# A change to a kernel

A Trainium2 kernel in raw Bass. Each change is traced through the code before it is run; then its result is given, and at the end why.

## The inputs

From the reference program:

~~~python
D_MODEL = 1024
BATCH = 1
SEQ = 256
DEPTH = 2
HALF = D_MODEL // 2
HGRN_HEADS = 4
HGRN_DIM = HALF // HGRN_HEADS
HGRN_CHUNK = 64
FOX_HEADS = 8
FOX_DIM = HALF // FOX_HEADS
LRU_WIDTH = HALF
LRU_BLOCKS = 8
LRU_BLOCK_DIM = LRU_WIDTH // LRU_BLOCKS
LRU_C = 8.0
CONV_WIDTH = 4
SB_HEADS = 8
SB_DIM = HALF // SB_HEADS
Q_BLOCK = 128
D_FF = -(-8 * D_MODEL // (3 * 256)) * 256
N_EVEN = (DEPTH + 1) // 2
N_ODD = DEPTH // 2
ALPHA = (2 * DEPTH) ** 0.25
BETA = (8 * DEPTH) ** -0.25
EVEN_IN = 7 * HALF + FOX_HEADS
ODD_IN = 2 * LRU_WIDTH + 3 * HALF
EPS = 1e-5
N_EVEN_2 = (DEPTH + 1) // 2
N_ODD_2 = DEPTH // 2
EPS_2 = 1e-6
NEG = -1e30
TINY = 1e-30
D_FF_2 = 2816
NUM_BUCKETS = 32
MAX_DISTANCE = 2048
N_BIAS_COLS = 16
MLA_HEADS = 8
MLA_Q_RANK = 256
MLA_KV_RANK = 128
MLA_NOPE = 64
MLA_ROPE = 32
MLA_V = 64
MLA_QK_DIM = MLA_NOPE + MLA_ROPE
ROPE_THETA = 10000.0
DIL_PATTERNS = ((128, 1), (512, 4), (2048, 16))
DIL_HEADS_PER_GROUP = 4
DIL_HEAD_DIM = 64
DIL_BIAS_COL0 = 0
def setup_inputs(seed=0):
    out = dict(first_inputs(seed))
    for name, value in second_inputs(seed + 1).items():
        if name != "x":
            out[name + "_2"] = value
    return out
def setup_inputs(seed=0):
    import zlib
    import numpy as np
    out = dict(_drawn_inputs(seed))
    spreads = {}
    factors = {'ev_fox_bf': 64.0,
     'hgrn_lb': 5.408,
     'ev_hgrn_norm_g': 8.0,
     'od_conv_b': 3.952,
     'od_gate_a_b': 8.0,
     'od_gate_x_b': 8.0,
     'mla_q_a_norm_2': 7.171,
     'mla_kv_a_norm_2': 4.145,
     'mla_q_norm_2': 6.943,
     'mla_k_norm_2': 7.062,
     'dil_q_norm_2': 8.0,
     'dil_k_norm_2': 8.0,
     'swa_q_norm_2': 8.0,
     'swa_k_norm_2': 8.0,
     'swa_sinks_2': 200.0,
     'nsa_q_norm_2': 8.0,
     'nsa_k_norm_2': 8.0,
     'nsa_cmp_pos_2': 3.539,
     'ffn2_norm_2': 3.333}
    for name, (base, spread) in spreads.items():
        noise = np.random.default_rng([zlib.crc32(name.encode()), seed]).standard_normal(out[name].shape)
        drawn = base * np.exp(spread * noise) if base else spread * noise
        out[name] = __import__('jax').numpy.asarray(drawn.astype(out[name].dtype))
    for name, factor in factors.items():
        out[name] = (out[name] * factor).astype(out[name].dtype)
    return out
~~~

## The kernel

This version passes the check below. Parts that the changes do not touch are left out, as marked.

~~~python
from contextlib import ExitStack
from dataclasses import dataclass
import numpy as np
import concourse.bass as bass
from concourse import mybir
F32 = mybir.dt.float32
F32R = mybir.dt.float32r
ALU = mybir.AluOpType
ACT = mybir.ActivationFunctionType
AX = mybir.AxisListType
P = 128
S = 256
TT = S // P
D = 1024
KD = D // P
HALF = D // 2
NH = HALF // P
D_FF = 2816
FT = D_FF // P
ALPHA = 4 ** 0.25
EPS_LN = 1e-5
EPS_RMS = 1e-6
NEG = -1e30
FLT_MAX = 3.0e38
SLOTS = 4
# ... lines 26 to 33 left out
HD = 64
MLA_H, MLA_NOPE, MLA_ROPE = 8, 64, 32
MLA_QK = MLA_NOPE + MLA_ROPE
N_CMP, CMP_STRIDE, CMP_LEN = 15, 16, 32
class Mark:
    def __init__(self, nc, name):
        self.sem = nc.alloc_semaphore(name)
        self.at = 0
    def after(self, n):
        return self.sem, self.at + n
    def passed(self, n):
        self.at += n
# ... lines 46 to 53 left out
class Steps:
    def __init__(self, nc, name):
        self.sem = nc.alloc_semaphore(name)
        self.n = 0
    def done(self, eng, ins):
        self.n += 1
        ins.then_inc(self.sem, 1)
        eng.wait_ge(self.sem, self.n)
# ... lines 62 to 66 left out
class Core:
    def __init__(self, nc, w, out):
        self.nc, self.w, self.out = nc, w, out
        sb = nc.alloc_sbuf_tensor
        self.ident = sb("ident", [P, P], F32)
        self.ones = sb("ones", [P, S], F32)
        self.causal = sb("causal", [P, S], F32)
# ... lines 74 to 77 left out
        self.act_hi, self.act_lo = self.act_both[:, :, 0, :], self.act_both[:, :, 1, :]
# ... lines 79 to 83 left out
        self.spare = sb("gains_and_squares", [P, 3, D], F32)
# ... lines 85 to 90 left out
        self.bias_dram = nc.dram_tensor("bias_rows_dram", (28, 3 * P), F32).ap()
        self.ps = nc.alloc_psum_tensor("banks", [P, 8, BANK], F32)
        self.diag = sb("diag_rrms", [P, TT, P], F32)
        self.eps = sb("eps", [P, 2], F32)
        self.fox_bias = sb("fox_bias", [8, 1], F32)
        self.loaded = Mark(nc, "loaded")
        self.x_loaded = Mark(nc, "x_loaded")
        self.params_loaded = Mark(nc, "params_loaded")
# ... lines 99 to 102 left out
        self.split_ready = Mark(nc, "split_ready")
        self.acc_done = Mark(nc, "acc_done")
        self.rows_ready = Mark(nc, "rows_ready")
        self.consts_ready = Mark(nc, "consts_ready")
# ... lines 107 to 119 left out
        self.product_copied = Mark(nc, "product_copied")
# ... lines 121 to 130 left out
        self.flipped = Mark(nc, "flipped")
        self.flip_copied = Mark(nc, "flip_copied")
# ... lines 133 to 137 left out
        self.act_b = Mark(nc, "act_b")
# ... lines 139 to 148 left out
        self.mix_ready = Mark(nc, "mix_ready")
        self.fox_ready = Mark(nc, "fox_ready")
# ... lines 151 to 157 left out
        self.part_used = nc.alloc_semaphore("part_used")
# ... lines 159 to 163 left out
        self.parts, self.part0, self.next_hi, self.next_lo = [], {}, 0, 0
# ... lines 165 to 167 left out
    def plan_weights(self):
# ... lines 169 to 179 left out
        def columns(name, mat, k, width, order=None):
            self.first[name], self.part0[name] = len(self.items), len(self.parts)
            for b in order or range(-(-width // BANK)):
# ... lines 183 to 187 left out
                src = mat[:, c:c + n].rearrange("(k p) n -> p k n", p=P)
# ... lines 189 to 249 left out
        _, k, w = self.parts[n].raw.shape
        return self.ring_hi[self.parts[n].slot][:, 0:k * w].rearrange("p (k n) -> p k n", k=k)
    def lo(self, n):
        _, k, w = self.parts[n].raw.shape
        return self.ring_lo[self.parts[n].slot][:, 0:k * w].rearrange("p (k n) -> p k n", k=k)
    def split_hi(self, act, until):
        for n in range(self.next_hi, until):
# ... lines 257 to 261 left out
            if part.last_in_slot >= 0:
                act.wait_ge(self.part_used, part.last_in_slot + 1)
            act.activation(self.hi(n), part.raw, ACT.Copy).then_inc(self.part_hi, 1)
        self.next_hi = max(self.next_hi, until)
    def split_lo(self, dve, until):
        for n in range(self.next_lo, until):
            part = self.parts[n]
            dve.wait_ge(self.part_hi, n + 1)
            dve.tensor_tensor(self.lo(n), part.raw, self.hi(n).bitcast(F32), ALU.subtract).then_inc(self.part_split, 1)
# ... lines 271 to 277 left out
    def load_weights(self, sp, until):
        while self.issued < min(until, len(self.items)):
            j = self.issued
            if j >= SLOTS:
                sp.wait_ge(self.weights_used, j - SLOTS + 1)
            for g, (dst, src) in enumerate(self.items[j]):
                sp.dma_start(dst, src).then_inc(self.weights_in[j % SLOTS] if j else self.first_in[g], 16)
            self.issued += 1
# ... lines 286 to 296 left out
GAIN_AT = {name: i for i, name in enumerate(HEAD_GAINS)}
LN_AT = {"ln_g": len(HEAD_GAINS), "ln_b": len(HEAD_GAINS) + 4 * KD}
N_ROWS2 = LN_AT["ln_b"] + 4 * KD
def flat_rows(ap):
    s = ap.shape
    if len(s) == 1:
        return ap.rearrange("(r c) -> r c", c=P)
    if len(s) == 2:
        return ap.rearrange("a (r c) -> (a r) c", c=P)
# ... lines 306 to 359 stand in the diff
    loads.append((k.small[:], w["const_small"]))
    for i, name in enumerate(HEAD_GAINS):
        src = w["nsa_k_norm_2"][0, int(name[-1]):int(name[-1]) + 1, :] if name.startswith("nsa_k") else w[name]
        loads += [(rows2[i:i + 1, half * HD:half * HD + HD], src) for half in range(2)]
    loads.append((k.fox_bias[:], w["ev_fox_bf"].rearrange("a h -> h a")))
    for name, row in LN_AT.items():
        loads.append((rows2[row:row + 4 * KD, :], flat_rows(w[name])))
    rb = w["rel_bias_2"]
    loads += [(table, w["const_bias_tables"]), (rel[0:32, 0:12], rb[:, 0:12]), (rel[0:32, 12:20], rb[:, 0:8]),
              (rel[0:32, 20:28], rb[:, 8:16]), (rel[32:32 + MASK_SETS, :], w["const_bias_sets"])]
    return loads
def parameter_columns(k, pe, rows, rows2, table, rel, bias):
    pe.wait_ge(*k.params_loaded.after(0))
    pe.transpose(k.ps[:, 4, 0:N_ROWS], rows[0:N_ROWS, :], k.ident[0:N_ROWS, 0:N_ROWS])
    pe.transpose(k.ps[:, 5, 0:N_ROWS2], rows2[0:N_ROWS2, :], k.ident[0:N_ROWS2, 0:N_ROWS2])
    pe.matmul(k.ps[0:BIAS_HEADS, 6, 0:3 * P], rel, table, start=True, stop=True).then_inc(k.pe_c.sem, 1)
def copy_parameters(k, dve, bias):
    dve.wait_ge(*k.pe_c.after(1))
    dve.tensor_copy(bias, k.ps[0:BIAS_HEADS, 6, 0:3 * P]).then_inc(k.dve_c.sem, 1)
# ... lines 379 to 381 left out
    for _ in range(n):
        pe.matmul(k.ps[:, bank, 0:S], k.ones[:, 0:P], k.ones[:], start=True, stop=True)
def load_gains(k, block, layer_norm, gains, free=()):
    k.gains = gains
    @block.sync
    def _(sp):
        i, j = layer_norm
        if k.finished.at:
            sp.wait_ge(*k.finished.after(0))
        for mark in free:
            sp.wait_ge(*mark)
        for n, name in enumerate(("ln_g", "ln_b")):
            row = k.w[name][i, j:j + 1, :]
            sp.dma_start(gains[:, n], row.to_broadcast([P, D])).then_inc(k.gains_loaded.sem, 16)
    k.gains_loaded.passed(32)
def norm(k, block, residual, layer_norm=None, rms=None, rows=False):
    ps, x, st = k.ps, k.x, k.st
# ... lines 399 to 406 left out
    banks = (2, 3, 6, 7)
# ... lines 408 to 512 left out
    def _(pe):
        for t in (1, 0):
# ... lines 515 to 520 left out
            for m, q in enumerate((0, 4, 1, 5, 2, 6, 3, 7)):
                c = S * (q // 4) + P * t
                ins = pe.transpose(ps[:, banks[q % 4], c:c + P], x[:, t, P * q:P * q + P], k.ident[:])
                if m % 2 and t == 0:
                    ins.then_inc(k.flipped.sem, 1)
# ... lines 526 to 531 left out
    ready = [k.split_ready.after(q + 1) for q in range(KD)]
# ... lines 533 to 542 left out
        ins = dve.tensor_tensor(k.x[:, t], k.x[:, t], k.gb[:, op], (ALU.mult, ALU.add)[op])
# ... lines 544 to 551 left out
    def _(dve):
        for t in (1, 0):
            acc = k.ps[:, 2 * t:2 * t + 2, :].rearrange("p b n -> p (b n)")
            dve.wait_ge(*k.acc[t])
            dve.scalar_tensor_tensor(out=k.x[:, t], in0=acc, scalar=scale[:, t:t + 1], in1=k.x[:, t],
                                     op0=ALU.mult, op1=ALU.add).then_inc(k.normed_ready.sem, 1)
    @block.sync
    def _(sp):
        for t in (1, 0):
            sp.wait_ge(*k.normed_ready.after(2 - t))
            sp.dma_start(k.out[0, P * t:P * t + P, :], k.x[:, t]).then_inc(k.stored.sem, 16)
        sp.wait_ge(*k.stored.after(16 * TT))
    k.normed_ready.passed(TT)
    k.stored.passed(16 * TT)
def split_products(pe, out, left, right, start, stop, **more):
    pe.matmul(out, left[0], right[0], start=start, stop=False, **more)
# ... lines 568 to 579 stand in the diff
    if late:
        load_gains(k, block, enter["layer_norm"], k.gb)
    done = [0]
    for kind, dst, width in pieces:
# ... lines 584 to 587 left out
    def _(act):
        def copy_results(i):
            kind, dst, width = pieces[i]
            for n in range(done[i + 1] - done[i]):
                if n == 0:
                    act.wait_ge(k.part_used, n0 + per * (i + 1))
# ... lines 594 to 598 left out
                else:
                    rows, tiles = min(P, width), -(-min(S, width) // P)
                    act.activation(dst(n), ps[0:rows, bank(i, n), 0:S * tiles].rearrange("p (m s) -> p m s", m=tiles),
                                   ACT.Copy, scale=factors[i] if factors else 1.0).then_inc(k.product_copied.sem, 1)
        for i in range(len(pieces)):
            for g in range(per):
                k.split_hi(act, n0 + per * i + g + 1)
                if g == per - 1 and i:
                    copy_results(i - 1)
                if side:
# ... lines 609 to 614 stand in the diff
    def _(dve):
        for m in range(per * len(pieces)):
            k.split_lo(dve, n0 + m + 1)
            if late and m in finish_at:
                finish_norm(k, dve, finish_at.index(m))
# ... lines 620 to 625 stand in the diff
            if i >= 2:
                pe.wait_ge(*k.product_copied.after(done[i - 1]))
            for g in range(per):
                n = n0 + per * i + g
                wh, wl = k.hi(n), k.lo(n)
                pe.wait_ge(k.part_split, n + 1)
                for e in range(2):
                    q = 2 * g + e
                    start, stop = q == 0, q == kt - 1
                    if i == 0 and ready:
                        pe.wait_ge(*ready[q])
# ... lines 637 to 648 left out
                ins.then_inc(k.part_used, 1)
# ... lines 650 to 652 left out
    def _(sp):
        for dst, src in loads:
            sp.dma_start(dst, src).then_inc(k.params_loaded.sem, 16)
        k.load_weights(sp, first + len(pieces) + SLOTS)
    k.product_copied.passed(done[-1])
    k.finished.passed(late)
class OutProduct:
    def __init__(self, k, name, kt):
        self.k, self.kt = k, kt
        self.first, self.n0 = k.first[name], k.part0[name]
        self.parts = kt
        self.n1 = self.n0 + kt
# ... lines 665 to 689 left out
        def _(sp):
            k.load_weights(sp, self.first + 2 + SLOTS)
# ... lines 692 to 696 left out
    def _(act):
        k.split_hi(act, out.n1 + 2)
    @block.vector
    def _(dve):
        k.split_lo(dve, out.n1 + 2)
    @block.tensor
    def _(pe):
        for m in range(out.parts - 2):
            out.part(pe, m)
        out.last_parts(pe)
    out.weights(block)
def feed_forward(k, block, name, enter, gains=None, ahead=RING, then="sqrt_and_others"):
    ps, nc = k.ps, k.nc
    first, n0 = k.first[name], k.part0[name]
    n1 = n0 + 2 * FT
# ... lines 712 to 715 left out
    ready, half_r = norm(k, block, **enter)
# ... lines 717 to 721 left out
    with ExitStack() as ctx:
        def sb(part, shape, dt):
            return ctx.enter_context(nc.sbuf_tensor(f"{name}_{part}", shape, dt))
# ... lines 725 to 933 left out
def softmax_attention(k, softmaxes, first_tile, base=None, fill=(0, 0, 0)):
    nc, ps = k.nc, k.ps
    M, G = len(softmaxes), len(softmaxes[0]["units"])
# ... lines 937 to 940 left out
    base = base or (lambda p: None)
# ... lines 942 to 945 left out
    with ExitStack() as ctx:
        def sb(name, shape):
            return ctx.enter_context(nc.sbuf_tensor(f"att{k.uid()}_{name}", shape, F32))
        spare = k.spare[:].rearrange("p r n -> p (r n)")
# ... lines 950 to 952 left out
        nmax_u, rows = sb("nmax_u", [P, M, TT, G]), sb("rows", [P, M, TT, G])
        nmax, den, fac, esink = (sb(n, [P, M, TT]) for n in ("nmax", "den", "fac", "esink"))
        block = ctx.enter_context(nc.Block())
# ... lines 956 to 1068 left out
        def _(pool):
            for m in range(M):
                pool.wait_ge(*k.dve_a.after(m + 1))
                if m >= DIAGS:
                    pool.wait_ge(*k.probs_flipped.after(G * (m - DIAGS + 1)))
                pool.tensor_tensor(diag[:, m % DIAGS], bc(k.ident[:], 1, TT), bc(fac[:, m, :], 2, P), ALU.mult)\
                    .then_inc(k.pool_a.sem, 1)
        @block.scalar
        def _(act):
            def exponentials(m):
# ... lines 1079 to 1083 left out
                for u in range(G):
# ... lines 1085 to 1087 left out
                    for t in range(TT):
                        a, b = blocks[t]
                        ins = act.activation(probs[:, n % DEPTH, a:b], logits[:, n % DEPTH, a:b], ACT.Exp,
                                             bias=top[:, t:t + 1], scale=-1.0, accum_out=rows[:, m, t, u:u + 1])
# ... lines 1092 to 1107 left out
class Attention:
    def __init__(self, k, ctx, pairs, first_tile, base=None, banks=(4, 5, 6, 7), started=(), values_in=None):
        self.k, self.pairs, self.first_tile = k, pairs, first_tile
        self.base = base or (lambda tile: None)
        self.banks, self.started, self.values_in = banks, started, values_in
# ... lines 1113 to 1118 left out
        M, G = self.M, self.G
        def sb(name, shape):
            return ctx.enter_context(k.nc.sbuf_tensor(f"att{k.uid()}_{name}", shape, F32))
        self.probs = sb("probs", [P, self.DEPTH, 3 * P])
        self.probs_T = k.spare[:].rearrange("p r n -> p (r n)").rearrange("p (r j n) -> p r j n", r=self.RING_T, j=2)
        self.nmax_u, self.rows = sb("nmax_u", [P, M, 2, TT, G]), sb("rows", [P, M, 2, TT, G])
# ... lines 1125 to 1134 left out
    def mixed(self, tile):
# ... lines 1136 to 1203 left out
    def vector(self, dve, i):
# ... lines 1205 to 1231 left out
        def factors(m):
# ... lines 1233 to 1310 left out
    def passed(self):
        k, duos, M = self.k, self.duos, self.M
        for mark, n in ((k.scores_ready, duos), (k.heads_ready, duos), (k.logits_ready, 2 * duos),
                        (k.probs_flipped, 2 * duos), (k.pool_a, 2 * duos), (k.probs_T_ready, duos), (k.act_a, duos),
                        (k.probs_ready, M), (k.dve_a, M), (k.dve_b, sum(not self.plain(m) for m in range(M)))):
            mark.passed(n)
        tiles = self.pairs[-1]["tile"] + 1
        k.act_b.passed(tiles)
        k.heads_done.passed(tiles)
def attend(k, block, att, out=None, parts_at=None, split_at=None, other_tiles=None):
    def tile_waits(pe, m):
        for tile in (m // 2 * 2, m // 2 * 2 + 1):
            if tile >= att.first_tile and tile - att.first_tile <= att.pairs[-1]["tile"]:
                pe.wait_ge(*k.heads_done.after(tile - att.first_tile + 1))
# ... lines 1325 to 1327 left out
    def _(pool):
        att.scale(pool)
    @block.tensor
    def _(pe):
        for i in range(att.steps):
            att.tensor(pe, i)
            for m in (parts_at or {}).get(i, ()):
                tile_waits(pe, m)
                out.part(pe, m)
        if out:
            tile_waits(pe, out.parts - 1)
            out.last_parts(pe)
    @block.vector
    def _(dve):
        for i in range(att.steps):
            att.vector(dve, i)
            if i in (split_at or {}):
                k.split_lo(dve, out.n0 + split_at[i])
    @block.scalar
    def _(act):
        for i in range(att.steps):
            att.scalar(act, i)
            if i in (split_at or {}):
                k.split_hi(act, out.n0 + split_at[i])
    att.passed()
# ... lines 1353 to 1357 left out
class Hgrn:
    DIFF = {10: 0, 11: 1, 13: 2, 14: 3, 16: 4, 17: 5, 19: 6, 20: 7}
    EXP = {11: 0, 12: 1, 14: 2, 15: 3, 17: 4, 18: 5, 20: 6, 21: 7}
# ... lines 1361 to 1369 stand in the diff
        self.B = k.xn[:, 1, :].rearrange("p (h s) -> p h s", h=H)
        self.X = sb("levels", [P, self.BUFS, H * S])
        self.sT = sb("scores_T", [P, H, 3, P])
        self.lbs, self.lb, self.oml, self.top, self.tot = (
            k.spare[:, 2, c:c + n] for c, n in ((128, 12), (140, 4), (144, 4), (148, 4), (152, 4)))
        self.ng = k.spare[:, 2, 0:P]
        self.o2, self.sil = (k.spare[:, i, :].rearrange("p (t n) -> p t n", t=TT) for i in range(2))
# ... lines 1377 to 1379 left out
        self.mixed = k.xn[:, :, 0:HALF]
    def heads(self, ap):
        return ap.rearrange("p t (h n) -> p (t h) n", h=self.H)
    def half(self, ap, i, second):
# ... lines 1384 to 1389 left out
    def start(self, block):
        k, w = self.k, self.k.w
        @block.sync
        def _(sp):
            sp.dma_start(self.masks, w["const_hgrn_masks"]).then_inc(k.loaded.sem, 16)
            sp.dma_start(self.ng, w["ev_hgrn_norm_g"].to_broadcast([P, P])).then_inc(k.loaded.sem, 16)
            k.load_weights(sp, SLOTS + 1)
            sp.wait_ge(*k.dve_c.after(1))
            sp.dma_start(k.bias_dram, self.params["bias"]).then_inc(k.bias_stored.sem, 16)
# ... lines 1399 to 1414 left out
    def tensor(self, pe, m):
        k, ps, H = self.k, self.k.ps, self.H
# ... lines 1417 to 1441 left out
        if m == 22:
            pe.wait_ge(*k.level_kept.after(len(LEVELS) + 1))
            for t in range(TT):
                for h in range(H):
                    for s in range(t + 1):
# ... lines 1447 to 1452 stand in the diff
            act.wait_ge(*k.dve_a.after(1))
            act.activation(self.lbs, self.lbs, ACT.Exp).then_inc(k.act_a.sem, 1)
            act.wait_ge(*k.product_copied.after(2))
            act.activation(self.key, self.z, ACT.Sigmoid, scale=-1.0).then_inc(k.act_a.sem, 1)
# ... lines 1457 to 1460 left out
        if m in self.EXP:
# ... lines 1462 to 1464 left out
            act.activation(self.half(x, i, 0), self.half(x, i, 0), ACT.Exp, scale=-1.0)
            act.activation(self.half(x, i, 1), self.half(x, i, 1), ACT.Exp).then_inc(k.level_exp.sem, 1)
# ... lines 1467 to 1470 left out
            act.wait_ge(*k.pe_b.after(1))
            act.wait_ge(*k.bias_stored.after(16))
            act.activation(self.o2, self.o, ACT.Square).then_inc(k.act_a.sem, 1)
# ... lines 1474 to 1479 stand in the diff
            copy_parameters(k, dve, self.params["bias"])
            row = k.cols[:, PARAM_AT["hgrn_lb"]:PARAM_AT["hgrn_lb"] + 12]
            k.dve.done(dve, dve.tensor_tensor(self.top, row[:, 0:4], row[:, 4:8], ALU.max))
            k.dve.done(dve, dve.tensor_tensor(self.top, self.top, row[:, 8:12], ALU.max))
            dve.tensor_tensor(self.lbs.rearrange("p (r c) -> p r c", r=3), row.rearrange("p (r c) -> p r c", r=3),
                              bc(self.top, 1, 3), ALU.subtract).then_inc(k.dve_a.sem, 1)
# ... lines 1486 to 1505 left out
        if m in self.DIFF:
# ... lines 1507 to 1511 left out
            dve.tensor_tensor(self.level(i).rearrange("p (r c) -> p r c", c=2 * c), pairs,
                              pairs[:, :, c - 1:c].to_broadcast([P, H * S // (2 * c), 2 * c]),
                              ALU.subtract).then_inc(k.level_diff.sem, 1)
# ... lines 1515 to 1531 left out
        if m == 28:
            dve.wait_ge(*k.act_a.after(6))
# ... lines 1534 to 1566 stand in the diff
                                  k.act_hi[:, n:n + 2].bitcast(F32), ALU.subtract).then_inc(k.split_ready.sem, 1)
    def passed(self):
        k, N = self.k, len(LEVELS)
        for mark, n in ((k.loaded, 32), (k.act_a, 7), (k.dve_a, 4), (k.dve_c, 1), (k.pe_b, 1), (k.pe_c, 1),
                        (k.pool_a, 1), (k.pool_b, 1), (k.level_diff, N), (k.level_exp, N), (k.level_scaled, N),
                        (k.level_made, N + 1), (k.level_kept, N + 1), (k.mix_ready, 1), (k.flipped, 2),
                        (k.flip_copied, 2)):
            mark.passed(n)
        ready = k.split_ready.after(2)
        k.split_ready.passed(2)
        return ready
def log_sigmoid_parts(k, act, dve_mark, act_mark, x, a, n):
    k.act.done(act, act.activation(a, x, ACT.Abs))
    k.act.done(act, act.activation(a, a, ACT.Exp, scale=-1.0))
    return act.activation(a, a, ACT.Ln, bias=1.0)
class Fox:
    H = 8
    def __init__(self, k, ctx, q, key, v, f, c):
        self.k, self.q, self.key, self.v, self.f, self.c = k, q, key, v, f, c
        self.one = ctx.enter_context(k.nc.sbuf_tensor("fox_one_hot", [self.H, self.H, P], F32))
        self.lf = k.r_rows[0:self.H, :]
    def start(self, block):
        k, H = self.k, self.H
        @block.gpsimd
        def _(pool):
            pool.tensor_copy(self.one[:], k.ident[0:H, 0:H].unsqueeze(2).to_broadcast([H, H, P]))\
                .then_inc(k.fox_ready.sem, 1)
# ... lines 1594 to 1600 stand in the diff
            act.preload_act_table_set("natural_log_exp_and_others")
            act.wait_ge(*k.params_loaded.after(0))
# ... lines 1603 to 1617 stand in the diff
                    v=lambda s: self.v[:, s, HD * h:HD * h + HD], bias=self.k.causal,
                    extra=(self.one[:, h, :], self.c))
class Side:
    def __init__(self, *parts):
        self.parts = parts
    def tensor(self, pe, m):
        for x in self.parts:
            x.tensor(pe, m)
    def scalar(self, act, m):
        for x in self.parts:
            x.scalar(act, m)
# ... lines 1629 to 1635 stand in the diff
        fox = Fox(k, ctx, qb, kb, vb, fb, c)
        def feature(dst):
            return "feature", lambda m: dst[:, 2 * m:2 * m + 2, :], HALF
# ... lines 1639 to 1653 stand in the diff
        k.fox_ready.passed(2)
# ... lines 1655 to 1661 stand in the diff
        self.k, self.gr, self.a, self.u, self.r, self.ig = k, gr, a, u, r, ig
        def sb(name, shape):
            return ctx.enter_context(k.nc.sbuf_tensor(f"lru_{name}", shape, F32))
        self.pad = sb("padded", [P, NH, S + 3])
        self.xc, self.th, self.g3 = (sb(n, [P, NH, S]) for n in ("xc", "th", "g3"))
        self.wa, self.wx = sb("wa", [P, NH, HD]), sb("wx", [P, NH, HD])
        self.sp8, self.sl = sb("sp8", [P, NH]), sb("sl", [P, NH])
        self.col = {n: k.cols[:, PARAM_AT[n]:PARAM_AT[n] + 4] for n in
                    ("od_conv_b", "od_gate_a_b", "od_gate_x_b", "od_lru_lambda")}
    def loads(self, block, n0):
        k, w = self.k, self.k.w
        @block.sync
        def _(sp):
            sp.wait_ge(k.part_used, n0 + 1)
            sp.dma_start(self.wa[:], w["od_gate_a_w"][0].rearrange("(t n) i j -> (n i) t j", n=2)).then_inc(k.loaded.sem, 16)
            sp.dma_start(self.wx[:], w["od_gate_x_w"][0].rearrange("(t n) i j -> (n i) t j", n=2)).then_inc(k.loaded.sem, 16)
        @block.gpsimd
        def _(pool):
            pool.wait_ge(k.part_used, n0 + 1)
            pool.memset(self.pad[:, :, 0:3], 0.0).then_inc(k.pool_a.sem, 1)
    def gate(self, n):
        return self.k.ps[:, 4 + n % 4, S * (n // 4):S * (n // 4) + S]
    def tensor(self, pe, m):
# ... lines 1685 to 1690 left out
        for n in range(4) if m == 8 else range(4, 8):
            t, mat = n // 2, (self.wx if n % 2 else self.wa)
            if n >= 4:
                pe.wait_ge(*k.act_b.after(n - 3))
            for b in range(2):
                rows = slice(HD * b, HD * b + HD)
                ins = pe.matmul(self.gate(n)[rows, :], mat[rows, t, :], self.xc[rows, t, :], start=True, stop=True)
            ins.then_inc(k.pe_a.sem, 1)
    def scalar(self, act, m):
# ... lines 1700 to 1703 left out
        if m in (12, 14):
            for n in range(4) if m == 12 else range(4, 8):
                t, which = n // 2, n % 2
                act.wait_ge(*k.pe_a.after(n + 1))
                act.activation((self.ig if which else self.r)[:, t, :], self.gate(n), ACT.Sigmoid,
                               bias=self.col["od_gate_x_b" if which else "od_gate_a_b"][:, t:t + 1])\
# ... lines 1710 to 1775 left out
    def end(self, block, read):
        k, g3 = self.k, self.g3
        @block.scalar
        def _(act):
            act.wait_ge(*read)
            act.wait_ge(*k.dve_b.after(4))
            act.activation(k.act_hi[:, 0:NH, :], g3[:], ACT.Copy).then_inc(k.act_b.sem, 1)
        @block.vector
        def _(dve):
            dve.wait_ge(*k.act_b.after(3 * NH + 4))
            dve.tensor_tensor(k.act_lo[:, 0:NH, :], g3[:], k.act_hi[:, 0:NH, :].bitcast(F32), ALU.subtract)\
               .then_inc(k.dve_b.sem, 1)
# ... lines 1788 to 1793 left out
        ready = k.dve_b.after(5)
        k.dve_b.passed(5)
        return ready
def stick_masks(k, block, minus, shut, tri, n0):
    @block.gpsimd
    def _(pool):
# ... lines 1800 to 1803 left out
        for c in (0, 2 * P):
            for buf, fill in ((minus, 0.0), (shut, NEG)):
                pool.affine_select(out=buf[:, c:c + P], in_=buf[:, c:c + P], compare_op=ALU.is_gt, fill=fill,
                                   base=0, pattern=[[1, P]], channel_multiplier=-1)
        pool.affine_select(out=tri[:], in_=tri[:], compare_op=ALU.is_ge, fill=0.0, base=0,
                           pattern=[[-1, P]], channel_multiplier=1).then_inc(k.pool_b.sem, 1)
def stick_breaking(k, block, dead, q, key, v, minus, shut, tri, out, lru_ready):
    nc, ps = k.nc, k.ps
    H = 8
# ... lines 1813 to 1820 left out
    def mixed(pair):
        return ps[:, 7, S * (pair % 2):S * (pair % 2) + S]
    @block.tensor
    def _(pe):
        def rows(h):
# ... lines 1826 to 1892 left out
    def _(dve):
# ... lines 1894 to 1907 left out
        def finish(pair):
            dve.wait_ge(*k.act_b.after(pair + 1))
            dve.tensor_tensor(k.act_lo[:, NH + pair], mixed(pair),
                              k.act_hi[:, NH + pair].bitcast(F32), ALU.subtract).then_inc(k.heads_done.sem, 1)
# ... lines 1912 to 1926 left out
def odd_layer(k, block, enter):
    with ExitStack() as ctx:
        def sb(name, shape):
            return ctx.enter_context(k.nc.sbuf_tensor(f"od_{name}", shape, F32))
# ... lines 1931 to 1933 left out
        n0 = k.part0["od_in"]
        def feature(dst, at=0):
# ... lines 1936 to 1938 left out
        product(k, block, "od_in", KD, [feature(lru.pad, 3), feature(gr), feature(qd), feature(kd),
                                        ("token", lambda t: vd[:, t, :], HALF)], enter, then=None,
                factors=[1.0, 1.0, HD ** -0.5, 1.0, 1.0], side=lru, finish_at=(13, 15))
        out = OutProduct(k, "od_out", KD)
        ready = lru.end(block, (k.part_used, out.n0))
        stick_breaking(k, block, lru.th[:].rearrange("p a b -> p (a b)"), qd, kd, vd, minus, shut, tri, out, ready)
        out.weights(block)
def new_stage(k):
    stage = ExitStack()
    k.open_ring(stage)
    return stage, stage.enter_context(k.nc.Block())
# ... lines 1950 to 1958 stand in the diff
    return stage, block
DELTA = np.arange(3 * P) - (P - 1)
MASK_SETS = 5
BIAS_HEADS = 12 + 8 + 8
def bias_tables():
# ... lines 1964 to 1968 left out
    causal = DELTA >= 0
# ... lines 1970 to 1976 left out
def small_tables():
# ... lines 1978 to 1981 left out
    end = np.arange(16) * CMP_STRIDE + CMP_LEN - 1
# ... lines 1983 to 1991 left out
def load_bias(k, eng, dst, first, n):
    eng.wait_ge(*k.bias_stored.after(16))
    src = bass.AP(k.bias_dram.tensor, first * 3 * P, [[1, P], [3 * P, n], [1, S]])
    eng.dma_start(dst, src).then_inc(k.bias_loaded.sem, 16)
# ... lines 1996 to 1998 left out
def mla(k, z):
    nc, ps, w = k.nc, k.ps, k.w
    H, QK = MLA_H, MLA_QK
    with ExitStack() as ctx:
        def sb(name, shape):
            return ctx.enter_context(nc.sbuf_tensor(f"mla_{name}", shape, F32))
        qT, kT = sb("qT", [QK, H, S]), sb("kT", [QK, H, S])
        kv = sb("kv", [P, TT, H, P])
        with ExitStack() as inner:
            def sbi(name, shape):
                return inner.enter_context(nc.sbuf_tensor(f"mla_{name}", shape, F32))
# ... lines 2010 to 2020 left out
                def _(sp):
                    sp.dma_start(gains[:, 0], w["mla_q_norm_2"].to_broadcast([P, QK])).then_inc(k.loaded.sem, 16)
                    sp.dma_start(gains[:, 1], w["mla_k_norm_2"].to_broadcast([P, QK])).then_inc(k.loaded.sem, 16)
                @block.scalar
                def _(act):
                    for t in range(TT):
                        for i, (a, b) in enumerate(lat):
                            act.activation(cn[:, t, a:b], z[:, t, a:b], ACT.Square,
                                           scale=(b - a) ** -0.5, accum_out=ss[:, 2 * t + i:2 * t + i + 1])\
                               .then_inc(k.act_a.sem, 1)
                    act.wait_ge(*k.dve_a.after(1))
                    act.activation(ss[:], ss[:], ACT.Sqrt).then_inc(k.act_a.sem, 1)
# ... lines 2033 to 2049 left out
                def _(pe):
                    keep_warm(k, pe, 10, 7)
                    pe.wait_ge(*k.dve_a.after(2))
                    for m in range(3):
                        for t in range(TT):
                            ins = pe.transpose(ps[:, m, P * t:P * t + P], cn[:, t, P * m:P * m + P], k.ident[:])
                        ins.then_inc(k.pe_a.sem, 1)
# ... lines 2057 to 2078 left out
                def _(dve):
                    for t in range(TT):
                        if t == 0:
                            dve.wait_ge(*k.pe_a.after(1))
                        else:
                            dve.wait_ge(k.weights_used, j + 1)
                        q = qk[:, 0, t].rearrange("p h d -> p (h d)")
                        dve.tensor_copy(q[:, 0:BANK], ps[:, 4 * t, :])
                        dve.tensor_copy(q[:, BANK:768], ps[:, 4 * t + 1, 0:256])
                @block.scalar
                def _(act):
                    for t in range(TT):
                        if t == 0:
                            act.wait_ge(*k.pe_a.after(1))
                        else:
                            act.wait_ge(k.weights_used, j + 1)
                        act.activation(kv[:, t], ps[:, 4 * t + 2:4 * t + 4, :].rearrange("p b (h d) -> p (b h) d", d=P),
                                       ACT.Copy)
                @block.gpsimd
                def _(pool):
                    for t in range(TT):
                        pool.tensor_copy(qk[:, 1, t, :, MLA_NOPE:QK], bc(z[:, t, 384:416], 1, H))
                @block.sync
                def _(sp):
                    k.load_weights(sp, j + 1 + SLOTS)
# ... lines 2104 to 2115 left out
            with nc.Block() as block:
                @block.gpsimd
                def _(pool):
                    k.pool.done(pool, pool.tensor_copy(qk[:, 1, :, :, 0:MLA_NOPE], kv[:, :, :, 0:MLA_NOPE]))
                    pool.sem_inc(k.pool_a.sem, 1)
                    pool.wait_ge(*k.dve_a.after(2))
                    rotary(k, pool, k.pool, 1)
                    pool.sem_inc(k.pool_a.sem, 1)
                @block.scalar
                def _(act):
# ... lines 2126 to 2130 left out
                    for n in range(2 * H // 2):
                        which, m = n // (H // 2), n % (H // 2)
                        act.wait_ge(*k.pe_a.after(n + 1))
                        dst = (kT if which else qT)[:, 2 * m:2 * m + 2, :]
# ... lines 2135 to 2177 left out
def norm_and_flip(k, name, src, n_blocks, q_blocks, dst, tiles, gates=None):
    nc, ps = k.nc, k.ps
    B = n_blocks
    with ExitStack() as ctx:
        def sb(part, shape):
            return ctx.enter_context(nc.sbuf_tensor(f"{name}_{part}", shape, F32))
# ... lines 2184 to 2294 left out
            def _(dve):
                dve.wait_ge(*k.bias_loaded.after(16))
# ... lines 2297 to 2306 left out
    z, bias = k.layer_views((TT, 2720), (12, S))
    @block.sync
    def _(sp):
        sp.wait_ge(*k.acc[0])
        load_bias(k, sp, bias[:], 0, 12)
# ... lines 2312 to 2319 left out
def compressed(k, z, zT, q_tile, gate, vblk, prT):
    nc, ps, w = k.nc, k.ps, k.w
    G, H, C, GC = 2, 8, N_CMP, 2 * N_CMP
    small = k.small
    j = k.first["cmp_w1"]
    with ExitStack() as ctx:
        def sb(name, shape):
            return ctx.enter_context(nc.sbuf_tensor(f"cmp_{name}", shape, F32))
# ... lines 2328 to 2337 left out
            def _(sp):
                sp.dma_start(w2[:], w["nsa_cmp_w2_2"][0].rearrange("a p d -> p a d")).then_inc(k.loaded.sem, 16)
                k.load_weights(sp, j + 1 + SLOTS)
# ... lines 2341 to 2462 left out
def sparse_layer(k, stage, block, enter):
    nc, w = k.nc, k.w
    assert S // 64 <= 16
    with ExitStack() as ctx:
        def sb(name, shape):
            return ctx.enter_context(nc.sbuf_tensor(f"cd_{name}", shape, F32))
        z, bias = k.layer_views([TT, 2072], [16, S])
# ... lines 2470 to 2475 left out
        def _(sp):
            sp.wait_ge(*k.acc[0])
            load_bias(k, sp, bias[:], 12, 16)
            sp.dma_start(sink[:, 0, :], w["swa_sinks_2"].to_broadcast([P, 8])).then_inc(k.bias_loaded.sem, 16)
# ... lines 2480 to 2483 left out
            def _(dve):
                dve.wait_ge(*k.bias_loaded.after(32))
                dve.tensor_scalar(sink[:, 1, :], sink[:, 0, :], -1.0, None, ALU.mult)
# ... lines 2487 to 2505 left out
        H = 8
# ... lines 2507 to 2543 left out
    stage, block = first_block(k)
# ... lines 2545 to 2560 left out
~~~

## The check

Each version is built for the chip and then run in the instruction-level simulator with its race detector on. The run must end, and the outputs must be finite and agree with the reference within bounds. A version can fail by a data race, a semaphore race, a deadlock, NaN or inf, wrong values, a read of memory that it has not written, or a refusal by the build. The simulator fills memory that was never written with NaN and refuses most reads of bytes that still belong to an earlier tile.

## Change 1, to the kernel above

~~~diff
--- before.py
+++ after.py
@@ -306,54 +306,59 @@
     if len(s) == 3:
         return ap.rearrange("a b (r c) -> (a b r) c", c=P)
     return ap.rearrange("a b (r l) c -> (a b r) (l c)", l=2)
-def begin(k, loads):
-    nc, w, ps = k.nc, k.w, k.ps
-    with nc.Block() as block:
-        @block.sync
-        def _(sp):
+def begin(k, block, loads):
+    w, ps = k.w, k.ps
+    @block.sync
+    def _(sp):
+        for t in range(TT):
+            sp.dma_start(k.x[:, t], w["x"][0, P * t:P * t + P, :]).then_inc(k.x_loaded.sem, 16)
+        half = len(loads) // 2
+        for j, group in enumerate((loads[:half], loads[half:])):
+            k.load_weights(sp, j + 1)
+            for dst, src in group:
+                sp.dma_start(dst, src).then_inc(k.params_loaded.sem, 16)
+        k.load_weights(sp, 3)
+    @block.scalar
+    def _(act):
+        for q in range(0, KD, 2):
+            act.wait_ge(*k.flipped.after(q // 2 + 1))
+            act.activation(k.act_hi[:, q:q + 2], ps[:, 4 + q // 2, :], ACT.Copy).then_inc(k.flip_copied.sem, 1)
+    @block.gpsimd
+    def _(pool):
+        k.pool.done(pool, pool.memset(k.ident[:], 0.0))
+        pool.affine_select(out=k.ident[:], in_=k.ident[:], compare_op=ALU.not_equal, fill=1.0, base=0,
+                           pattern=[[-1, P]], channel_multiplier=1).then_inc(k.consts_ready.sem, 1)
+        pool.memset(k.ones[:], 1.0)
+        k.pool.done(pool, pool.memset(k.causal[:], 0.0))
+        pool.affine_select(out=k.causal[:], in_=k.causal[:], compare_op=ALU.is_ge, fill=NEG, base=P,
+                           pattern=[[-1, S]], channel_multiplier=1).then_inc(k.consts_ready.sem, 1)
+    @block.tensor
+    def _(pe):
+        pe.wait_ge(*k.consts_ready.after(1))
+        pe.wait_ge(*k.x_loaded.after(16 * TT))
+        for q in range(KD):
             for t in range(TT):
-                sp.dma_start(k.x[:, t], w["x"][0, P * t:P * t + P, :]).then_inc(k.x_loaded.sem, 16)
-            k.load_weights(sp, 2)
-            for dst, src in loads:
-                sp.dma_start(dst, src).then_inc(k.params_loaded.sem, 16)
-            k.load_weights(sp, SLOTS)
-        @block.scalar
-        def _(act):
-            for q in range(0, KD, 2):
-                act.wait_ge(*k.flipped.after(q // 2 + 1))
-                act.activation(k.act_hi[:, q:q + 2], ps[:, 4 + q // 2, :], ACT.Copy).then_inc(k.flip_copied.sem, 1)
-        @block.gpsimd
-        def _(pool):
-            k.pool.done(pool, pool.memset(k.ident[:], 0.0))
-            pool.affine_select(out=k.ident[:], in_=k.ident[:], compare_op=ALU.not_equal, fill=1.0, base=0,
-                               pattern=[[-1, P]], channel_multiplier=1).then_inc(k.consts_ready.sem, 1)
-            pool.memset(k.ones[:], 1.0)
-            k.pool.done(pool, pool.memset(k.causal[:], 0.0))
-            pool.affine_select(out=k.causal[:], in_=k.causal[:], compare_op=ALU.is_ge, fill=NEG, base=P,
-                               pattern=[[-1, S]], channel_multiplier=1)
-        @block.tensor
-        def _(pe):
-            pe.wait_ge(*k.consts_ready.after(1))
-            pe.wait_ge(*k.x_loaded.after(16 * TT))
-            for q in range(KD):
-                for t in range(TT):
-                    c = S * (q % 2) + P * t
-                    ins = pe.transpose(ps[:, 4 + q // 2, c:c + P], k.x[:, t, P * q:P * q + P], k.ident[:])
-                if q % 2:
-                    ins.then_inc(k.flipped.sem, 1)
-        @block.vector
-        def _(dve):
-            dve.memset(k.eps[:, 0:1], EPS_LN)
-            dve.memset(k.eps[:, 1:2], EPS_RMS)
-            for q in range(0, KD, 2):
-                dve.wait_ge(*k.flip_copied.after(q // 2 + 1))
-                dve.tensor_tensor(k.act_lo[:, q:q + 2], ps[:, 4 + q // 2, :].rearrange("p (q s) -> p q s", q=2),
-                                  k.act_hi[:, q:q + 2].bitcast(F32), ALU.subtract)
+                c = S * (q % 2) + P * t
+                ins = pe.transpose(ps[:, 4 + q // 2, c:c + P], k.x[:, t, P * q:P * q + P], k.ident[:])
+            if q % 2:
+                ins.then_inc(k.flipped.sem, 1)
+    @block.vector
+    def _(dve):
+        dve.memset(k.eps[:, 0:1], EPS_LN)
+        dve.memset(k.eps[:, 1:2], EPS_RMS)
+        for q in range(0, KD, 2):
+            dve.wait_ge(*k.flip_copied.after(q // 2 + 1))
+            dve.tensor_tensor(k.act_lo[:, q:q + 2], ps[:, 4 + q // 2, :].rearrange("p (q s) -> p q s", q=2),
+                              k.act_hi[:, q:q + 2].bitcast(F32), ALU.subtract).then_inc(k.split_ready.sem, 1)
+        dve.wait_ge(*k.consts_ready.after(2))
     k.x_loaded.passed(16 * TT)
     k.params_loaded.passed(16 * len(loads))
-    k.consts_ready.passed(1)
+    k.consts_ready.passed(2)
     k.flipped.passed(KD // 2)
     k.flip_copied.passed(KD // 2)
+    ready = [k.split_ready.after(q // 2 + 1) for q in range(KD)]
+    k.split_ready.passed(KD // 2)
+    return ready
 def param_loads(k, rows, rows2, table, rel):
     w = k.w
     loads = [(rows[PARAM_AT[name]:PARAM_AT[name] + n, :], flat_rows(w[name])) for name, n in PARAM_ROWS]
@@ -568,12 +573,11 @@
     pe.matmul(out, left[0], right[1], start=False, stop=False, **more)
     return pe.matmul(out, left[1], right[0], start=False, stop=stop, **more)
 def product(k, block, name, kt, pieces, enter=None, ahead=2, then="sqrt_and_others", loads=(), scaled=False,
-            factors=None, side=None, finish_at=(11, 13)):
+            factors=None, side=None, finish_at=(11, 13), ready=None):
     ps = k.ps
     first, n0 = k.first[name], k.part0[name]
     per = kt // 2
     n1 = n0 + per * len(pieces)
-    ready = None
     if enter:
         ready, _ = norm(k, block, **enter)
     late = bool(enter) and k.unfinished
@@ -609,6 +613,8 @@
                     side.scalar(act, per * i + g)
         k.split_hi(act, n1 + ahead)
         copy_results(len(pieces) - 1)
+        if side:
+            side.scalar(act, n1 - n0)
         if then:
             act.preload_act_table_set(then)
     @block.vector
@@ -620,6 +626,8 @@
             if side:
                 side.vector(dve, m)
         k.split_lo(dve, n1 + min(ahead, 2))
+        if side:
+            side.vector(dve, n1 - n0)
     @block.tensor
     def _(pe):
         for i, (kind, dst, width) in enumerate(pieces):
@@ -1361,9 +1369,10 @@
     ROUND = {9: 0, 10: 1, 11: 2, 13: 3, 14: 4, 16: 5, 17: 6, 19: 7, 20: 8}
     KEEP = {13: 0, 14: 1, 15: 2, 17: 3, 18: 4, 20: 5, 21: 6, 23: 7, 24: 8}
     BUFS = 3
-    def __init__(self, k, ctx, q, z, v, g, key, params):
+    def __init__(self, k, ctx, q, z, v, g, key, params, read):
         self.k, self.q, self.z, self.v, self.g, self.key, self.params = k, q, z, v, g, key, params
         H = self.H = HGRN_HEADS
+        self.read = read
         def sb(name, shape):
             return ctx.enter_context(k.nc.sbuf_tensor(f"hgrn_{name}", shape, F32))
         self.masks = k.xn[:, 0, :].rearrange("p (l n) -> p l n", n=P)
@@ -1447,6 +1456,14 @@
                         ins = pe.matmul(self.o[:, t, P * h:P * h + P], self.sT[:, h, t + s, :],
                                         self.v[:, s, P * h:P * h + P], start=s == 0, stop=s == t)
             ins.then_inc(k.pe_b.sem, 1)
+        if m == 30:
+            pe.wait_ge(*k.mix_ready.after(1))
+            for n in range(NH):
+                for t in range(TT):
+                    c = S * (n % 2) + P * t
+                    ins = pe.transpose(ps[:, 4 + n // 2, c:c + P], self.mixed[:, t, P * n:P * n + P], k.ident[:])
+                if n % 2:
+                    ins.then_inc(k.flipped.sem, 1)
     def scalar(self, act, m):
         k = self.k
         if m == 8:
@@ -1474,6 +1491,12 @@
         if m == 30:
             act.wait_ge(*k.dve_a.after(4))
             act.activation(self.rms[:], self.ssq[:], ACT.Sqrt).then_inc(k.act_a.sem, 1)
+        if m == 32:
+            act.wait_ge(*self.read)
+            for n in (0, 2):
+                act.wait_ge(*k.flipped.after(n // 2 + 1))
+                act.activation(k.act_hi[:, n:n + 2], k.ps[:, 4 + n // 2, :].rearrange("p (q s) -> p q s", q=2),
+                               ACT.Copy).then_inc(k.flip_copied.sem, 1)
     def vector(self, dve, m):
         k, H, ps = self.k, self.H, self.k.ps
         if m == 7:
@@ -1534,33 +1557,13 @@
             k.dve.done(dve, dve.tensor_reduce(self.ssq[:], self.heads(self.o2), AX.X, ALU.add))
             dve.tensor_scalar(self.ssq[:], self.ssq[:], 1.0 / HGRN_DIM, EPS_LN, ALU.mult, ALU.add)\
                .then_inc(k.dve_a.sem, 1)
-    def end(self, block, read):
-        k, ps = self.k, self.k.ps
-        @block.vector
-        def _(dve):
+        if m == 31:
             dve.wait_ge(*k.act_a.after(7))
             k.dve.done(dve, dve.reciprocal(self.rms[:], self.rms[:]))
             k.dve.done(dve, dve.tensor_tensor(self.heads(self.o2), self.heads(self.o), bc(self.rms[:], 2, P), ALU.mult))
             dve.wait_ge(*k.pool_a.after(1))
             dve.tensor_tensor(self.mixed, self.o2, self.sil, ALU.mult).then_inc(k.mix_ready.sem, 1)
-        @block.tensor
-        def _(pe):
-            pe.wait_ge(*k.mix_ready.after(1))
-            for n in range(NH):
-                for t in range(TT):
-                    c = S * (n % 2) + P * t
-                    ins = pe.transpose(ps[:, 4 + n // 2, c:c + P], self.mixed[:, t, P * n:P * n + P], k.ident[:])
-                if n % 2:
-                    ins.then_inc(k.flipped.sem, 1)
-        @block.scalar
-        def _(act):
-            act.wait_ge(*read)
-            for n in (0, 2):
-                act.wait_ge(*k.flipped.after(n // 2 + 1))
-                act.activation(k.act_hi[:, n:n + 2], ps[:, 4 + n // 2, :].rearrange("p (q s) -> p q s", q=2),
-                               ACT.Copy).then_inc(k.flip_copied.sem, 1)
-        @block.vector
-        def _(dve):
+        if m == 32:
             for n in (0, 2):
                 dve.wait_ge(*k.flip_copied.after(n // 2 + 1))
                 dve.tensor_tensor(k.act_lo[:, n:n + 2], ps[:, 4 + n // 2, :].rearrange("p (q s) -> p q s", q=2),
@@ -1594,7 +1597,13 @@
     def tensor(self, pe, m):
         pass
     def vector(self, dve, m):
-        pass
+        k, f = self.k, self.f
+        if m == 32:
+            dve.wait_ge(*k.act_b.after(1))
+            k.dve.done(dve, dve.scalar_tensor_tensor(out=f, in0=f, scalar=0.0, in1=self.lf, op0=ALU.min,
+                                                     op1=ALU.subtract))
+            k.dve.done(dve, dve.tensor_scalar(f, f, -1.0, None, ALU.mult))
+            dve.tensor_tensor_scan(self.c, k.ones[0:self.H, :], f, 0.0, ALU.mult, ALU.add).then_inc(k.fox_ready.sem, 1)
     def scalar(self, act, m):
         k = self.k
         if m == 31:
@@ -1603,15 +1612,6 @@
             act.wait_ge(*k.product_copied.after(13))
             k.act.done(act, act.activation(self.f, self.f, ACT.Identity, bias=k.fox_bias[:]))
             log_sigmoid_parts(k, act, None, None, self.f, self.lf, 1).then_inc(k.act_b.sem, 1)
-    def end(self, block):
-        k, f = self.k, self.f
-        @block.vector
-        def _(dve):
-            dve.wait_ge(*k.act_b.after(1))
-            k.dve.done(dve, dve.scalar_tensor_tensor(out=f, in0=f, scalar=0.0, in1=self.lf, op0=ALU.min,
-                                                     op1=ALU.subtract))
-            k.dve.done(dve, dve.tensor_scalar(f, f, -1.0, None, ALU.mult))
-            dve.tensor_tensor_scan(self.c, k.ones[0:self.H, :], f, 0.0, ALU.mult, ALU.add).then_inc(k.fox_ready.sem, 1)
     def unit(self, h):
         r = slice(HD * (h % 2), HD * (h % 2) + HD)
         return dict(q=lambda t: self.q[r, h // 2, P * t:P * t + P], kT=self.key[r, h // 2, :],
@@ -1629,7 +1629,7 @@
     def vector(self, dve, m):
         for x in self.parts:
             x.vector(dve, m)
-def even_layer(k, block, params):
+def even_layer(k, block, ready, params):
     with ExitStack() as ctx:
         qa, fa, qb, kb, key, ia, ga, vb = k.layer_views(*[(NH, S)] * 5, *[(TT, HALF)] * 3)
         fb, c = k.diag[0:8, :, :].rearrange("p t n -> p (t n)"), k.layer[0:8, 8 * D:8 * D + S]
@@ -1639,15 +1639,13 @@
         def token(dst):
             return "token", lambda t: dst[:, t, :], HALF
         with ExitStack() as early:
-            hgrn = Hgrn(k, early, qa, fa, ia, ga, key, params)
+            hgrn = Hgrn(k, early, qa, fa, ia, ga, key, params, (k.part_used, k.part0["ev_out"]))
             fox.start(block)
             hgrn.start(block)
             product(k, block, "ev_in", KD, [feature(fa), feature(qa), token(ia), token(ga), feature(qb), feature(kb),
                                             ("feature", lambda m: fb.unsqueeze(1), 8), token(vb)],
-                    side=Side(hgrn, fox), factors=[1.0] * 4 + [HD ** -0.5] + [1.0] * 3, then=None)
+                    side=Side(fox, hgrn), factors=[1.0] * 4 + [HD ** -0.5] + [1.0] * 3, then=None, ready=ready)
             out = OutProduct(k, "ev_out", KD)
-            fox.end(block)
-            hgrn.end(block, (k.part_used, out.n0))
             hgrn_ready = hgrn.passed()
         k.act_b.passed(1)
         fox_ready = k.fox_ready.after(2)
@@ -1655,7 +1653,7 @@
         att = Attention(k, ctx, [dict(tile=p, first=True, last=True, units=[(fox.unit(2 * p), fox.unit(2 * p + 1))])
                                  for p in range(fox.H // 2)], NH, banks=(6, 7, 4, 5), started=(fox_ready, k.product_copied.after(-3)),
                         values_in=k.product_copied.after(0))
-        attend(k, block, att, out, {0: [0], 1: [1], 3: [2], 4: [3], 6: [4], 7: [5]}, {0: 4, 3: 6, 5: 8}, hgrn_ready)
+        attend(k, block, att, out, {0: [0], 1: [1], 3: [2], 4: [3], 6: [4], 7: [5]}, {0: 3, 1: 4, 3: 5, 4: 6, 5: 7, 6: 8, 7: 10}, hgrn_ready)
         out.weights(block)
 class Lru:
     def __init__(self, k, ctx, gr, a, u, r, ig):
@@ -1950,9 +1948,9 @@
 def first_block(k):
     rows, rows2 = k.xn[:, 1, 0:P], k.xn[:, 1, P:2 * P]
     table, rel = k.xn[0:32 + MASK_SETS, 1, 2 * P:5 * P], k.xn[0:32 + MASK_SETS, 1, 5 * P:5 * P + BIAS_HEADS]
-    begin(k, param_loads(k, rows, rows2, table, rel))
     stage, block = new_stage(k)
-    even_layer(k, block, dict(rows=rows, rows2=rows2, table=table, rel=rel, bias=k.spare[0:BIAS_HEADS, 0, 0:3 * P]))
+    ready = begin(k, block, param_loads(k, rows, rows2, table, rel))
+    even_layer(k, block, ready, dict(rows=rows, rows2=rows2, table=table, rel=rel, bias=k.spare[0:BIAS_HEADS, 0, 0:3 * P]))
     feed_forward(k, block, "ffn0", dict(residual=(ALPHA, 1.0), layer_norm=(0, 0)))
     odd_layer(k, block, dict(residual=(ALPHA, 1.0), layer_norm=(0, 1)))
     feed_forward(k, block, "ffn1", dict(residual=(ALPHA, 1.0), layer_norm=(1, 0)), gains=(1, 1))
~~~

### Trace

1. The diff, hunk by hunk.
 - `begin` drops its own `nc.Block()` and writes into the stage's block. The parameter loads go in two halves between `load_weights(1)`, `(2)` and `(3)`. The causal `affine_select` gains a `consts_ready` increment, the splits gain `split_ready`, and DVE ends on `consts_ready.after(2)`. It returns `ready`. PSUM banks 4 to 7.
 - `product` takes `ready`, and makes one extra `side.scalar` and `side.vector` call at m = n1 - n0 (32 for ev_in, 20 for od_in).
 - `Hgrn.end` is dissolved into tensor m 30, scalar m 32, vector m 31 and 32; `read` is passed in.
 - `Fox.end` becomes vector m 32.
 - `even_layer` reorders `Side(fox, hgrn)` and spreads `split_at`.
 - `first_block` opens the stage before `begin`.

2. Does `begin` order x, `ident` and the split? PE waits `consts_ready` 1 (the `ident` select) and `x_loaded` 32, the total of two DMAs. For q = 0,1 it fills bank 4 and raises `flipped` to 1; ACT copies bank 4; DVE waits `flip_copied` 1 and then subtracts. q = 6,7 is bank 7, count 4. PE never returns to a bank here, and ACT and DVE take each bank in turn. Closed by `act.wait_ge(*k.flipped.after(q // 2 + 1))` and `dve.wait_ge(*k.flip_copied.after(q // 2 + 1))`.

3. With the barrier gone, can the product read `act_hi` or `act_lo` early? `ready[q]` is `split_ready.after(q // 2 + 1)`: q 0 waits 1, q 3 waits 2, q 7 waits 4. The list has 8 entries and is built before `passed(4)`. The wait stands under `if i == 0 and ready`, before piece 0's matmuls. Later pieces follow on the same PE queue. DVE's increment covers ACT's copy through `flip_copied`. No gap remains.

4. Who else leaned on the barrier? `ones` is filled on Pool after the first `consts_ready` increment.
 - DVE waits 2 before any `split_lo` or side work. `memset(ones)` precedes the counted select in Pool's queue, and each Q7 core takes its share of successive instructions in order, so the second increment covers it.
 - PE waits only 1 itself, but every group has `pe.wait_ge(k.part_split, n + 1)`. That increment comes from `split_lo`, which stands behind DVE's wait for 2. So `ones`, `causal` and `eps` are covered for PE from its first group.
 - ACT's result copies follow `part_used`, hence PE.

5. Does Fox's `pool.tensor_copy(self.one[:], k.ident[0:H, 0:H]...)` read `ident` too early on the same queue? The Trainium skill's GPSIMD page warns that consecutive Pool instructions are not a barrier between cores. Between the select and the copy stands `k.pool.done(pool, pool.memset(k.causal[:], 0.0))`, which waits for a later instruction's completion on all eight cores. Each core has then passed the `ident` select, so the copy is safe.

6. Parameters: `params_loaded` totals 16·len(loads) over both halves, since `loads[:half]` and `loads[half:]` cover the list. `parameter_columns` waits `params_loaded.after(0)` after `passed`, so for the total. Fox's bias read has the same wait on ACT. The `masks` DMA goes to `xn[:,0]`, the rows to `xn[:,1]`: disjoint.
   The call of `parameter_columns` (banks 4 to 6) is left out; DVE consumes it at m 7. From PE's m 3 onward all four split counts have been awaited, which frees banks 4 to 7. Its exact m, and the body of `Hgrn.start` past the bias store, are unseen.

7. SP order: item 0, half the loads, item 1, the rest, item 2; then `Hgrn.start` asks for items 3 and 4. Item 4 waits `weights_used` 1, which comes from item 0's use. Then SP waits `dve_c` 1, from DVE at m 7. DVE at m 7 needs 8 parts, four to a piece: the first two pieces, already issued. No cycle.

8. PE at m 30 waits `mix_ready`, which DVE raises at m 31. Is there a circle?
 - DVE at m 31 first runs `split_lo(n0 + 32)`, needing `part_hi` for part 31. ACT splits that at the top of its m 31, behind `part_used` of an older slot occupant. PE has finished the parts before m 30.
 - DVE then needs `act_a` 7: ACT's Sqrt at m 30, which needs `dve_a` 4 from the m 28 block. ACT's Square needs `pe_b` from PE m 22.
 - ACT at m 31 runs `copy_results(6)`, needing `part_used` n0 + 28, and Fox's activations.
 None needs PE past 30. PE then does m 31, whose split DVE issued before the mix.

9. The tail. ACT runs `split_hi(n1 + 2)`, `copy_results(7)` waiting n0 + 32, then `side.scalar(32)`: `read` is `part0["ev_out"]`, the value that `out.n0` gave, so PE has finished reading `act_hi`. DVE runs `split_lo(n1 + 2)`, Fox's scan after `act_b` 1, then `act_lo` after `flip_copied` 5 and 6. Fox's `act_b` is issued at ACT m 31, before anything that DVE's m 32 holds up. `product_copied` 13 is six pieces of two plus one for `fb`: right, and those copies precede Fox at ACT m 31.

10. Counts: `flipped` and `flip_copied` stand at 4 after `begin`, then go to 6. `split_ready` is 4, then `Hgrn.passed` returns after(2) = 6, reached by DVE alone. `fox_ready` stays at total 2. `act_a` 7, `mix_ready` 1 and `pool_a` 1 are unchanged.

11. Banks 4 and 5 between the flip and attention: DVE's subtraction still precedes `att.vector` on its queue, and PE's transposes precede `att.tensor`. `fox_ready` now comes after the mix, so the start wait is not weaker. The waits inside `att.tensor` are left out. `mixed` overwrites `xn` behind the same `act_a` 7 wait as `end` had.

12. `split_at`: PE part 2 at step 3 needs split 3 (step 0); part 3 at step 4 needs 4 (step 1); part 4 at step 6 needs 5 (step 3); part 5 at step 7 needs 6 (step 4); parts 6 and 7 have 7 and 8 from steps 5 and 6. Step 7's 10 takes two parts of the next product. On a ring of four they wait for parts 4 and 5, the latter issued by PE at step 7 after heads that `att` steps up to 7 should supply. Ring size is unseen, but `ev_in`'s product loads up to item 11, past ev_out's two items, so the data is there.

13. The extra `side` calls reach `Lru` at m 20. The printed conditions are `m in (12, 14)` and `m == 8`; the rest is left out, and the printed lines do nothing at 20.

14. Weighing: no fault followed from the printed lines. The riskiest new access is the product's read of `act_hi`/`act_lo` without the barrier, closed by `pe.wait_ge(*ready[q])`; next comes PE's wait at m 30, met by DVE's m 31, which needs nothing later from PE. The forecast is a pass, with residual doubt on the unseen side work in banks 4 to 7 and the ring size.

Verdict before the run: it passes the check (chance of passing: 80 in 100).

### Result

The version passed the check. It also gave the right result on a Trainium2 chip.

## Why change 1 passed

A near version failed with a data race:

~~~text
PsumBankConflict: PSUM bank conflict (core 0): PE WRITE(banks) and the earlier Activation READ(banks) both use PSUM bank 2, partitions 0-31, and nothing orders them: the earlier instruction is Activation instruction #81 and engine PE is only synchronized with Activation instructions through #80.
Prior Instruction I-350 : ACT Activation wait:S[part_used]>=32 out=[dt.float32@layer_set+7168:[[8512, 128], [1, 512]]] in=[dt.float32@banks_set+1024:[[4096, 128], [1, 512]], 0, 1, 0] func=ActivationFunctionType.Copy  update:S[product_copied]++1
[cut]
~~~

From that version to this one:

~~~diff
--- before.py
+++ after.py
@@ -613,7 +613,7 @@
                     side.scalar(act, per * i + g)
         k.split_hi(act, n1 + ahead)
+        copy_results(len(pieces) - 1)
         if side:
             side.scalar(act, n1 - n0)
-        copy_results(len(pieces) - 1)
         if then:
             act.preload_act_table_set(then)
~~~

It holds because the last piece's copies come before Hgrn's ACT tail on one queue: `copy_results(len(pieces) - 1)`, then `side.scalar(act, n1 - n0)`. The Trainium skill's PSUM page calls the ScalarE queue strict FIFO. The tail's `flip_copied` increments let DVE write `act_lo` and raise `split_ready`, and `attend` is handed that count as `hgrn_ready`. A PE wait on it therefore also covers the copies out of the product's banks.

The near version has these two in reverse. Its message names ACT #81, with `S[part_used]>=32` (4·8 parts with n0 = 0) and input at `banks_set+1024`, which is 2·512, so bank 2: the first copy of the last piece. PE is ordered only through #80, likely the second flip copy, the instruction just before it. So a later PE write to bank 2, likely the out product's first part, was released by flips that no longer stood behind the copy. The writer's bank lines and the `other_tiles` wait are left out.

The deciding rule comes from the message and the PSUM page: two engines on one bank and quadrant must be ordered. Before the change, `Hgrn.end` queued its ACT work after the product, which gave the same order.

The trace in hindsight. The forecast was right. 

Step 9 decided it, listing ACT's tail as "`copy_results(7)` waiting n0 + 32, then `side.scalar(32)`", but it drew nothing from that order: its conclusion about `act_hi` rests on the `read` wait. Step 11 examined banks 4 and 5; the reuse of bank 2, the place where the near version broke, was never asked about, and step 14 ranked other accesses as riskiest.

Recounted and right: `product_copied` 13, `flip_copied` 6, `split_ready` 6, `part_used` 28 and 32, item 11. Steps 6, 11 and 13 rested partly on left-out lines. Step 12's "ring of four" was a guess. The pass settles these doubts for the checker, and the reported chip run gave the right result.

To carry over. When work moves from a later block into a product's tail, check which earlier accesses its semaphore increment also vouches for by queue order, above all the last copies out of PSUM banks that the next matmuls reuse.
